# A change to a kernel

A Trainium2 kernel in Tile. Each change is traced through the code before it is run; then its result is given, and at the end why.

## The inputs

From the reference program:

~~~python
D_MODEL = 1024
BATCH = 1
SEQ = 256
DEPTH = 2
RMS_EPS = 1e-6
Q_BLOCK = 128
NEG_INF = -1e30
T5_BUCKETS = 32
T5_MAX_EXACT = T5_BUCKETS // 2
T5_MAX_DISTANCE = 1024
DIFF_HEADS = 4
DIFF_HEAD_DIM = 64
DIFF_QK_WIDTH = DIFF_HEADS * 2 * DIFF_HEAD_DIM
DIFF_V_WIDTH = DIFF_HEADS * 2 * DIFF_HEAD_DIM
MOBA_HEADS = 4
MOBA_HEAD_DIM = 128
MOBA_BLOCK = 256
MOBA_TOPK = 3
MOBA_Q_CHUNK = 32
MOBA_WIDTH = MOBA_HEADS * MOBA_HEAD_DIM
MLA_HEADS = 8
MLA_Q_RANK = 256
MLA_KV_RANK = 128
MLA_NOPE_DIM = 64
MLA_ROPE_DIM = 32
MLA_V_DIM = 64
MLA_WIDTH = MLA_HEADS * MLA_V_DIM
ROPE_THETA = 10000.0
N_BRANCH = 3
BRANCH_WIDTH = 512
N_BIAS_HEADS = DIFF_HEADS + MOBA_HEADS
D_FF = 4 * D_MODEL
IN_SPLITS = (DIFF_QK_WIDTH, DIFF_QK_WIDTH, DIFF_V_WIDTH,
             MOBA_WIDTH, MOBA_WIDTH, MOBA_WIDTH,
             MLA_Q_RANK, MLA_KV_RANK, MLA_ROPE_DIM,
             N_BRANCH * D_MODEL)
IN_OFFSETS = tuple(sum(IN_SPLITS[:i + 1]) for i in range(len(IN_SPLITS) - 1))
def setup_inputs(seed: int = 0) -> dict:
    key = jax.random.key(seed)
    ks = jax.random.split(key, 20)
    def nrm(k, shape, scale):
        return jax.random.normal(k, shape, jnp.float32) * scale
    x = nrm(ks[0], (BATCH, SEQ, D_MODEL), 1.0)
    offsets = jax.random.randint(ks[1], (BATCH, 1), 0, 4096, dtype=jnp.int32)
    positions = offsets + jnp.arange(SEQ, dtype=jnp.int32)[None, :]
    return {
        'x': x,
        'positions': positions,
        'rel_bias': nrm(ks[2], (T5_BUCKETS, N_BIAS_HEADS), 0.5),
        'norm_mix_pre': 1.0 + nrm(ks[3], (DEPTH, D_MODEL), 0.05),
        'norm_mix_post': 1.0 + nrm(ks[4], (DEPTH, D_MODEL), 0.05),
        'norm_mlp_pre': 1.0 + nrm(ks[5], (DEPTH, D_MODEL), 0.05),
        'norm_mlp_post': 1.0 + nrm(ks[6], (DEPTH, D_MODEL), 0.05),
        'w_in': nrm(ks[7], (DEPTH, D_MODEL, D_IN), D_MODEL ** -0.5),
        'diff_lambda': nrm(ks[8], (DEPTH, 4, DIFF_HEAD_DIM), 0.1),
        'diff_subln': 1.0 + nrm(ks[9], (DEPTH, 2 * DIFF_HEAD_DIM), 0.05),
        'mla_q_norm': 1.0 + nrm(ks[10], (DEPTH, MLA_Q_RANK), 0.05),
        'mla_w_uq': nrm(ks[11], (DEPTH, MLA_Q_RANK, MLA_HEADS * (MLA_NOPE_DIM + MLA_ROPE_DIM)), MLA_Q_RANK ** -0.5),
        'mla_kv_norm': 1.0 + nrm(ks[12], (DEPTH, MLA_KV_RANK), 0.05),
        'mla_w_ukv': nrm(ks[13], (DEPTH, MLA_KV_RANK, MLA_HEADS * (MLA_NOPE_DIM + MLA_V_DIM)), MLA_KV_RANK ** -0.5),
        'w_branch': nrm(ks[14], (DEPTH, N_BRANCH, BRANCH_WIDTH, D_MODEL), BRANCH_WIDTH ** -0.5),
        'w_out': nrm(ks[15], (DEPTH, D_MODEL, D_MODEL), D_MODEL ** -0.5),
        'w_up': nrm(ks[16], (DEPTH, D_MODEL, D_FF), D_MODEL ** -0.5),
        'w_down': nrm(ks[17], (DEPTH, D_FF, D_MODEL), D_FF ** -0.5),
    }
def setup_inputs(seed=0):
    import zlib
    import numpy as np
    out = dict(_drawn_inputs(seed))
    spreads = {}
    factors = {'mla_q_norm': 5.9, 'mla_kv_norm': 3.0}
    for name, (base, spread) in spreads.items():
        noise = np.random.default_rng([zlib.crc32(name.encode()), seed]).standard_normal(out[name].shape)
        drawn = base * np.exp(spread * noise) if base else spread * noise
        out[name] = __import__('jax').numpy.asarray(drawn.astype(out[name].dtype))
    for name, factor in factors.items():
        out[name] = (out[name] * factor).astype(out[name].dtype)
    return out
~~~

## The kernel

This version passes the check below. Parts that the changes do not touch are left out, as marked.

~~~python
import math
from contextlib import ExitStack
import concourse.bass as bass
import concourse.tile as tile
from concourse import mybir
from concourse.masks import make_identity
from concourse._compat import with_exitstack
F32 = mybir.dt.float32
BF16 = mybir.dt.bfloat16
F32R = mybir.dt.float32r
I32 = mybir.dt.int32
AF = mybir.ActivationFunctionType
OP = mybir.AluOpType
D = 1024
S = 256
DEPTH = 2
KT = D // 128
# ... lines 18 to 20 left out
OFF = dict(dq=0, dk=512, dv=1024, mq=1536, mk=2048, mv=2560, c=3072, g=3488)
# ... lines 22 to 25 left out
SIN_COEF = (1.0, -0.1666666716337204, 0.008333330973982811, -0.00019840845197904855,
            2.7524476990947733e-06, -2.3874981991411914e-08)
BUCKET_START = tuple(range(17)) + (21, 27, 35, 46, 59, 77, 99, 128, 166, 216)
@with_exitstack
def trunk(ctx: ExitStack, tc: tile.TileContext, x, positions, rel_bias, norm_mix_pre, norm_mix_post,
          norm_mlp_pre, norm_mlp_post, w_in, diff_lambda, diff_subln, mla_q_norm, mla_w_uq,
          mla_kv_norm, mla_w_ukv, w_branch, w_out, w_up, w_down, onehot, inv_freq, out):
    nc = tc.nc
    PSUM = bass.MemoryType.PSUM
    consts = ctx.enter_context(tc.tile_pool(name="consts", bufs=1))
    raws = ctx.enter_context(tc.tile_pool(name="raws", bufs=4))
    whi = ctx.enter_context(tc.tile_pool(name="whi", bufs=6))
# ... lines 38 to 45 stand in the diff
    p_acc = ctx.enter_context(tc.tile_pool(name="pacc", bufs=4, space=PSUM))
    p_mm = ctx.enter_context(tc.tile_pool(name="pmm", bufs=2, space=PSUM))
    p_tr = ctx.enter_context(tc.tile_pool(name="ptr", bufs=2, space=PSUM))
    def slab_tile(shape, name):
        return slab.tile(shape, F32, tag="slab", name=name)
    def slab_r(name):
# ... lines 52 to 59 stand in the diff
        return p_acc.tile([128, 512], F32, tag="acc", name=name)
    def mm_tile(name):
        return p_mm.tile([128, 512], F32, tag="mm", name=name)
    def tr_tile(name):
# ... lines 64 to 89 stand in the diff
        nc.scalar.activation(dst_hi, src, AF.Copy)
        nc.vector.tensor_tensor(dst_lo, src, dst_hi.bitcast(F32), op=OP.subtract)
    def chunk(src, nk, c, name, parts=None):
        n = nk * c
        raw = raws.tile([128, 1024], F32, tag="raw", name=f"raw_{name}")
        rv = raw[:, :n].rearrange("p (k c) -> p k c", k=nk)
        nc.sync.dma_start(rv, src)
        hi = whi.tile([128, 1024], F32R, tag="hi", name=f"hi_{name}")
        lo = wlo.tile([128, 1024], F32R, tag="lo", name=f"lo_{name}")
        if parts is None:
            split(hi[:, :n], lo[:, :n], raw[:, :n])
        else:
            at = 0
            for v in parts(raw):
                m = v.shape[1] * v.shape[2]
                o = [t[:, at:at + m].rearrange("p (a b) -> p a b", a=v.shape[1]) for t in (hi, lo)]
                split(o[0], o[1], v)
                at += m
        return [(hi[:, k * c:(k + 1) * c], lo[:, k * c:(k + 1) * c]) for k in range(nk)]
    def wslice(w2d, k0, nk, c0, c):
        return w2d[k0 * 128:(k0 + nk) * 128, c0:c0 + c].rearrange("(k p) c -> p k c", p=128)
    def load_t(w2d, c0, c, name, kts=KT):
        nk = 1024 // c
        r = []
        for k0 in range(0, kts, nk):
            r += chunk(wslice(w2d, k0, nk, c0, c), nk, c, f"{name}_{k0}")
        return r
    def load_f(w2d, c0, name, kts=KT):
        r = []
        for k0 in range(0, kts, 4):
            r += chunk(wslice(w2d, k0, 4, c0, 256), 4, 256, f"{name}_{k0}")
        return [[(h[:, b * 128:(b + 1) * 128], l[:, b * 128:(b + 1) * 128]) for h, l in r] for b in range(2)]
    def mm3(ps, stat, mov, first, last):
        (sh, sl), (mh, ml) = stat, mov
        nc.tensor.matmul(ps, sh, mh, start=first, stop=False)
        nc.tensor.matmul(ps, sh, ml, start=False, stop=False)
        nc.tensor.matmul(ps, sl, mh, start=False, stop=last)
    def mm_group(ps, stats, movs):
        n = len(stats)
        for i in range(n):
            mm3(ps, stats[i], movs[i], i == 0, i == n - 1)
    def toks(act, t):
        return [(h[:, t * 128:(t + 1) * 128], l[:, t * 128:(t + 1) * 128]) for h, l in act]
    def new_act(name):
# ... lines 134 to 157 stand in the diff
        tc.add_manual_dep(i.ins, before.ins.name,
                          mybir.DependencyInfo(mybir.DependencyClass.NoSync, mybir.DependencyReason.DATA),
                          reason="issue order of one engine")
    def load_post(w, l, before):
        t = slab_tile([128, D], "wpost")
        row = w[l]
# ... lines 164 to 170 stand in the diff
            nc.scalar.activation(junk, ps2[h][:], AF.Square, scale=1.0 / 32.0, accum_out=parts[:, h:h + 1])
            nc.vector.tensor_tensor(yw[:, h * 512:(h + 1) * 512], ps2[h][:],
                                    wpost[:, h * 512:(h + 1) * 512], op=OP.mult)
        v = small_tile("pnv", 1)
        nc.vector.tensor_scalar(v, parts[:, 0:1], parts[:, 1:2], EPS if eps_col is None else eps_col,
                                op0=OP.add, op1=OP.add)
        q = small_tile("pnq", 1)
# ... lines 178 to 184 stand in the diff
    rope_s = consts.tile([128, 2, 32], F32, name="rope_s")
# ... lines 186 to 198 stand in the diff
        scr = dram.tile([9, 384], F32, name="scr")
        nc.gpsimd.dma_start(scr, cb)
        a = scr[:]
        nc.gpsimd.dma_start(bias, bass.AP(tensor=a.tensor, offset=a.offset,
                                          ap=[[1, 128], [384, 9], [1, 256]]))
    def setup_rope():
        pi = consts.tile([128, 2], I32, name="posi")
        nc.gpsimd.dma_start(pi, positions.rearrange("o (t p) -> p (o t)", p=128))
        fr = consts.tile([128, 16], F32, name="freq")
        nc.gpsimd.dma_start(fr, bass.AP(tensor=inv_freq.tensor, offset=inv_freq.offset, ap=[[0, 128], [1, 16]]))
# ... lines 209 to 215 stand in the diff
            for j in range(2):
                V.tensor_scalar(ang[:, t, j, :], fr, pf[:, t:t + 1], None, op0=OP.mult)
        V.tensor_scalar(k[:, :, 0, :], ang[:, :, 0, :], 1.0 / math.pi, MAGIC, op0=OP.mult, op1=OP.add)
        V.tensor_scalar(k[:, :, 1, :], ang[:, :, 1, :], 1.0 / math.pi, 0.5, op0=OP.mult, op1=OP.add)
        V.tensor_scalar(k[:, :, 1, :], k[:, :, 1, :], MAGIC, None, op0=OP.add)
        V.tensor_scalar(k, k, MAGIC, None, op0=OP.subtract)
        V.tensor_scalar(d, k, 0.5, MAGIC, op0=OP.mult, op1=OP.add)
        V.tensor_scalar(d, d, MAGIC, 2.0, op0=OP.subtract, op1=OP.mult)
        V.tensor_tensor(d, k, d, op=OP.subtract)
        V.tensor_tensor(d, d, d, op=OP.mult)
        V.tensor_scalar(d, d, -2.0, 1.0, op0=OP.mult, op1=OP.add)
        V.tensor_scalar(k[:, :, 1, :], k[:, :, 1, :], 0.5, None, op0=OP.subtract)
        for c in PI_PARTS:
            V.scalar_tensor_tensor(ang, k, -c, ang, op0=OP.mult, op1=OP.add)
        V.tensor_tensor(z, ang, ang, op=OP.mult)
        V.tensor_scalar(y, z, SIN_COEF[5], SIN_COEF[4], op0=OP.mult, op1=OP.add)
        for c in SIN_COEF[3::-1]:
            V.tensor_tensor(y, y, z, op=OP.mult)
            V.tensor_scalar(y, y, c, None, op0=OP.add)
        V.tensor_tensor(y, y, ang, op=OP.mult)
        V.tensor_tensor(y, y, d, op=OP.mult)
        V.tensor_copy(rope_c[:, :, 0:16], y[:, :, 1, :])
        V.tensor_copy(rope_c[:, :, 16:32], y[:, :, 1, :])
# ... lines 239 to 249 stand in the diff
        nc.vector.tensor_reduce(dots, pv, axis=mybir.AxisListType.X, op=OP.add)
        nc.scalar.activation(dots, dots, AF.Exp)
        for l in range(DEPTH):
            li = 0.8 - 0.6 * math.exp(-0.3 * l)
            nc.vector.tensor_scalar(lam[:, l:l + 1], dots[:, 2 * l:2 * l + 1], dots[:, 2 * l + 1:2 * l + 2], li,
# ... lines 255 to 262 stand in the diff
            row = bias[:, brow, 0:c1 - c0]
            back = bass.AP(tensor=row.tensor, offset=row.offset + c1 - c0 - 1, ap=[row.ap[0], [-1, c1 - c0]])
            nc.vector.tensor_tensor_reduce(out=e[:, c0:c1], in0=ps[:, c0:c1], in1=back,
                                           scale=-1.0, scalar=3e38, op0=OP.add, op1=OP.min,
                                           accum_out=nm[:, qt:qt + 1])
            last_exp[0] = nc.scalar.activation(e[:, c0:c1], e[:, c0:c1], AF.Exp, bias=nm[:, qt:qt + 1],
                                               scale=-1.0, accum_out=sm[:, qt:qt + 1])
        return e, sm
    def scores(q, k):
        ps = acc_tile("sc")
        nc.tensor.matmul(ps[:, 0:128], q[:, 0:128], k[:, 0:128], start=True, stop=True)
        nc.tensor.matmul(ps[:, 128:384], q[:, 128:256], k, start=True, stop=True)
        return ps
    def transpose_p(p):
# ... lines 277 to 283 stand in the diff
        rs = small_tile("rs", 2, 6)
        nc.vector.reciprocal(rs, sm)
        nc.vector.tensor_scalar(e[:, 0:128], e[:, 0:128], rs[:, 0:1], None, op0=OP.mult)
        nc.vector.tensor_scalar(e[:, 128:384], e[:, 128:384], rs[:, 1:2], None, op0=OP.mult)
# ... lines 288 to 296 stand in the diff
        rr = small_tile("rr", 2, 2)
        epst = small_tile("epst", 2, 2)
        rb = consts.tile([128, 256], F32, tag="rb", name="rb", bufs=1)
        wc = []
        for k0 in range(0, KT, 2):
# ... lines 302 to 314 stand in the diff
        ckv = slab_r("ckv")
        rope = work.tile([128, 2, 9, 32], F32, tag="rope", name="rope", bufs=1)
        cns = []
        for t in range(2):
            pc = pcs[t]
            cs = small_tile("cs", 2)
            nc.scalar.activation(junk[:, 0:256], pc[:, 0:256], AF.Square, scale=1.0 / 16.0, accum_out=cs[:, 0:1])
            nc.scalar.activation(junk[:, 256:384], pc[:, 256:384], AF.Square, scale=128.0 ** -0.5,
                                 accum_out=cs[:, 1:2])
            cv = small_tile("cv", 2)
            nc.vector.tensor_scalar(cv, cs, epst[:, t:t + 1], None, op0=OP.add)
            cr = small_tile("cr", 2)
            rpow(cr, cv, 2)
            cn = prep_tile("cn", 384)
            nc.scalar.activation(cn[:, 0:256], pc[:, 0:256], AF.Copy, scale=cr[:, 0:1])
            nc.vector.tensor_scalar(cn[:, 256:384], pc[:, 256:384], cr[:, 1:2], None, op0=OP.mult)
            nc.vector.tensor_scalar(rope[:, t, 8, :], pc[:, 384:416], rr[:, t:t + 1], None, op0=OP.mult)
            cns.append(cn)
        prb = tr_tile("prb")
        for t in range(2):
            nc.tensor.transpose(prb[:, t * 128:(t + 1) * 128], rr[:, t:t + 1].to_broadcast([128, 128]), ident[:])
        nc.vector.tensor_copy(rb, prb[:, :256])
        rb2 = rb[:, None, :].to_broadcast([128, 2, 256])
        def v_proj(off, name):
            w = load_t(win, off, 512, f"{name}{l}")
            v = slab_tile([128, 2, 512], name)
            for t in range(2):
                ps = mm_tile(f"p{name}")
                mm_group(ps[:], toks(act, t), w)
                nc.scalar.activation(v[:, t, :], ps[:], AF.Copy, scale=rr[:, t:t + 1])
            return v
        def qk_proj(off_q, off_k, p, scale, name):
            r = slab_tile([128, 2, 2, 256], f"{name}{p}")
            for j, off in ((0, off_q), (1, off_k)):
                w = load_f(win, off + p * 256, f"{name}{l}{p}{j}")
                ps = mm_tile(f"p{name}")
                for b in range(2):
                    mm_group(ps[:, b * 256:(b + 1) * 256], w[b], act)
                nc.vector.scalar_tensor_tensor(r[:, j], ps.rearrange("p (b s) -> p b s", b=2),
                                               scale if j == 0 else 1.0, rb2, op0=OP.mult, op1=OP.mult)
            return r
        def latents():
            for t in range(2):
                cn = cns[t]
                p = tr_tile("pcn")
                for j in range(3):
                    nc.tensor.transpose(p[:, j * 128:(j + 1) * 128], cn[:, j * 128:(j + 1) * 128], ident[:])
                for j, (dst, b, col) in enumerate(((cq, 0, 32 + 2 * l), (cq, 1, 33 + 2 * l), (ckv, 0, 36 + l))):
                    hi = dst[:, 0, b, t * 128:(t + 1) * 128]
                    lo = dst[:, 1, b, t * 128:(t + 1) * 128]
                    src = p[:, j * 128:(j + 1) * 128]
                    nc.scalar.activation(hi, src, AF.Copy, scale=cols[:, col:col + 1])
                    nc.vector.scalar_tensor_tensor(lo, src, cols[:, col:col + 1], hi.bitcast(F32),
                                                   op0=OP.mult, op1=OP.subtract)
        dv = v_proj(OFF['dv'], "dv")
        dqk = [qk_proj(OFF['dq'], OFF['dk'], p, 0.125, "dqk") for p in range(2)]
        if l == 0:
            setup_bias()
            setup_lam()
            setup_rope()
        latents()
        o_a = []
        for p in range(2):
            ot = out_r(f"oa{p}")
# ... lines 379 to 388 stand in the diff
                nc.vector.scalar_tensor_tensor(ratio, ratio, lam[:, l:l + 1], s1, op0=OP.mult, op1=OP.mult)
                se = small_tile("se", 2)
                nc.gpsimd.tensor_tensor(se, s1, s1, op=OP.mult)
                nc.gpsimd.tensor_scalar(se, se, EPS, None, op0=OP.mult)
                for qt, sl in ((0, slice(0, 128)), (1, slice(128, 384))):
# ... lines 394 to 405 stand in the diff
                                         scale=128.0 ** -0.5, accum_out=ss[:, qt:qt + 1])
                nc.gpsimd.tensor_tensor(ss, ss, se, op=OP.add)
                sr = small_tile("sr", 2)
                rpow(sr, ss, 2)
# ... lines 410 to 416 stand in the diff
                nc.scalar.activation(hi, pt2[:, :256], AF.Copy, scale=subc[:, l:l + 1])
                nc.vector.scalar_tensor_tensor(lo, pt2[:, :256], subc[:, l:l + 1], hi.bitcast(F32),
                                               op0=OP.mult, op1=OP.subtract)
        mv = v_proj(OFF['mv'], "mv")
        mqk = [qk_proj(OFF['mq'], OFF['mk'], p, 128.0 ** -0.5, "mqk") for p in range(2)]
        o_b = []
# ... lines 423 to 437 stand in the diff
                        lambda raw: [raw[:, :768].rearrange("p (h c) -> p h c", c=96)[:, :, 0:64],
                                     raw[:, :768].rearrange("p (h c) -> p h c", c=96)[:, :, 64:96]])
        (ukv,) = chunk(mla_w_ukv[l].rearrange("p (o c) -> p o c", o=1), 1, 1024, f"ukv{l}",
                       lambda raw: [raw.rearrange("p (h c) -> p h c", c=128)[:, :, 0:64],
                                    raw.rearrange("p (h c) -> p h c", c=128)[:, :, 64:128]])
        acq = [(cq[:, 0, j, :], cq[:, 1, j, :]) for j in range(2)]
        akv = [(ckv[:, 0, 0, :], ckv[:, 1, 0, :])]
        sc = 96.0 ** -0.5
        lqk = {}
        def sub(pairs, c0, c):
            return [(h[:, c0:c0 + c], lo[:, c0:c0 + c]) for h, lo in pairs]
        prq = mm_tile("prq")
# ... lines 450 to 464 stand in the diff
            mm_group(pv[:], toks(akv, t), sub([ukv], 512, 512))
            nc.scalar.activation(vl[:, t, :], pv[:], AF.Copy)
        prt = tr_tile("prt")
# ... lines 468 to 477 stand in the diff
        nc.vector.tensor_copy(kr[:32], prk[:32, 0:256])
        o_c = []
        for p in range(2):
            g = p
            for par in range(2):
                lqk[g, par] = slab_tile([128, 2, 2, 256], f"lqk{g}{par}")
            pq = mm_tile("pqn")
            for j in range(2):
                mm_group(pq[:, j * 256:(j + 1) * 256], sub(uq, (2 * g + j) * 128, 128), acq)
            pk = mm_tile("pkn")
            for j in range(2):
                mm_group(pk[:, j * 256:(j + 1) * 256], sub([ukv], (2 * g + j) * 128, 128), akv)
            for par in range(2):
                qv = pq[par * 64:(par + 1) * 64].rearrange("p (j s) -> p j s", j=2)
                kv = pk[par * 64:(par + 1) * 64].rearrange("p (j s) -> p j s", j=2)
                nc.scalar.activation(lqk[g, par][0:64, 0], qv, AF.Copy, scale=sc)
                nc.vector.tensor_copy(lqk[g, par][0:64, 1], kv)
            for i in range(4):
                nc.vector.tensor_copy(lqk[g, i % 2][64:96, 0, i // 2, :],
                                      qr[32 * i:32 * i + 32, g * 256:(g + 1) * 256])
            for par in range(2):
# ... lines 499 to 523 stand in the diff
                for j in range(2):
# ... lines 525 to 541 stand in the diff
                    nc.gpsimd.tensor_tensor(m, m, r, op=OP.add)
            mv_ = m.rearrange("p (b s) -> p b s", b=2)
            nc.scalar.activation(mixed[d][:, 0], mv_, AF.Copy)
# ... lines 545 to 574 stand in the diff
        GN = D_FF // 512
        wu = w_up[l]
        us = {}
        relus = []
        def up(g):
            us[g] = [out_r(f"u{p}") for p in range(2)]
# ... lines 581 to 590 stand in the diff
                    for j in range(4):
                        nc.tensor.transpose(pt[:, j * 128:(j + 1) * 128], r[:, j * 128:(j + 1) * 128], ident[:])
                    for p in range(2):
                        hi = us[g][p][:, 0, :, t * 128:(t + 1) * 128]
                        lo = us[g][p][:, 1, :, t * 128:(t + 1) * 128]
# ... lines 596 to 609 stand in the diff
                nc.scalar.activation(hi, rv, AF.Square)
                nc.gpsimd.tensor_tensor(r, r, r, op=OP.mult)
                nc.vector.tensor_tensor(lo, rv, hi.bitcast(F32), op=OP.subtract)
        accs = []
        held = []
        wd = w_down[l]
        def down(g):
            if not accs:
                accs.extend([acc_tile(f"pd{t}{h}") for h in range(2)] for t in range(2))
            for j in range(4):
                k = g * 4 + j
                (w,) = chunk(wslice(wd, k, 1, 0, D), 1, D, f"wd{l}_{k}")
                a = (us[g][j // 2][:, 0, j % 2, :], us[g][j // 2][:, 1, j % 2, :])
                if g < GN - 1:
                    for t in range(2):
                        acc_rows(accs, a, w, k, t, k == 0, False)
                else:
                    held.append((k, w, a))
        up(0)
        nc.vector.tensor_tensor(ep, ms, ms, op=OP.mult)
        nc.vector.tensor_scalar(ep, ep, EPS, None, op0=OP.mult)
        wpost = load_post(norm_mlp_post, l, relus[0])
        for g in range(1, GN):
# ... lines 633 to 653 stand in the diff
def kernel(**inputs):
    import numpy as _np
    import concourse.bacc as _bacc
    import concourse.tile as _tile
    from concourse import mybir as _mybir
    from concourse.bass_utils import run_bass_kernel_spmd as _run
    onehot = _np.zeros((32, 256), _np.float32)
    for i in range(256):
        onehot[max(b for b, s in enumerate(BUCKET_START) if s <= i), i] = 1.0
    inv_freq = _np.float32(10000.0) ** (-_np.arange(16, dtype=_np.float32) * _np.float32(2.0) / _np.float32(32.0))
    nc = _bacc.Bacc("TRN2", target_bir_lowering=False, num_devices=1)
    arrays, args = {}, []
    for name in _INS + ['onehot', 'inv_freq']:
# ... lines 667 to 670 left out
        args.append(nc.dram_tensor(f"in_{name}_dram", a.shape, _mybir.dt.from_np(a.dtype), kind="ExternalInput").ap())
    args.append(nc.dram_tensor("out_0_dram", (1, S, D), F32, kind="ExternalOutput").ap())
# ... lines 673 to 676 left out
~~~

## The check

Each version is built for the chip and then run in the instruction-level simulator with its race detector on. The run must end, and the outputs must be finite and agree with the reference within bounds. A version can fail by a data race, a semaphore race, a deadlock, NaN or inf, wrong values, a read of memory that it has not written, or a refusal by the build. The simulator fills memory that was never written with NaN and refuses most reads of bytes that still belong to an earlier tile. Tile gives a tile its slot at its first write; tiles of one tag take their slots in the order in which the code first writes them, while other ready work may be reordered; a deadlock over slots is found when the kernel is built.

## Change 1, to the kernel above

~~~diff
--- before.py
+++ after.py
@@ -38,8 +38,8 @@
     wlo = ctx.enter_context(tc.tile_pool(name="wlo", bufs=6))
     slab = ctx.enter_context(tc.tile_pool(name="slab", bufs=14))
     souts = ctx.enter_context(tc.tile_pool(name="souts", bufs=6))
-    gpool = ctx.enter_context(tc.tile_pool(name="gates", bufs=8))
-    work = ctx.enter_context(tc.tile_pool(name="work", bufs=7))
+    gpool = ctx.enter_context(tc.tile_pool(name="gates", bufs=12))
+    work = ctx.enter_context(tc.tile_pool(name="work", bufs=1))
     prep = ctx.enter_context(tc.tile_pool(name="prep", bufs=3))
     small = ctx.enter_context(tc.tile_pool(name="small", bufs=4))
     dram = ctx.enter_context(tc.tile_pool(name="dram", bufs=1, space=bass.MemoryType.DRAM))
@@ -52,8 +52,8 @@
         return slab.tile([128, 2, 2, 256], F32R, tag="slab", name=name)
     def out_r(name):
         return souts.tile([128, 2, 2, 256], F32R, tag="souts", name=name)
-    def work_tile(name, n=512):
-        return work.tile([128, n], F32, tag="work", name=name)
+    def work_tile(name, tag, n, bufs):
+        return work.tile([128, n], F32, tag=tag, name=name, bufs=bufs)
     def prep_tile(name, n=512):
         return prep.tile([128, n], F32, tag="prep", name=name)
     def acc_tile(name):
@@ -64,26 +64,30 @@
         return p_tr.tile([128, 512], F32, tag="tr", name=name)
     def small_tile(name, n=2, bufs=4):
         return small.tile([128, n], F32, tag=name, name=name, bufs=bufs)
-    xs = [consts.tile([128, D], F32, name=f"x{t}") for t in range(2)]
-    for t in range(2):
-        nc.sync.dma_start(xs[t], x[0, t * 128:(t + 1) * 128, :])
+    n_rows = 16 + 16 + 4 + 2 + 2
+    rows0 = consts.tile([16, 128], F32, name="rows0")
+    rows1 = consts.tile([n_rows - 16, 128], F32, name="rows1")
+    nc.scalar.dma_start(rows0, norm_mix_pre.rearrange("l (k p) -> (l k) p", p=128))
     ident = consts.tile([128, 128], F32, name="ident")
     make_identity(nc, ident[:])
     halves = consts.tile([128, 8], F32, name="halves")
     nc.gpsimd.memset(halves, -0.5)
-    n_rows = 16 + 16 + 4 + 2 + 2
-    rows = consts.tile([n_rows, 128], F32, name="rows")
-    nc.scalar.dma_start(rows[0:16], norm_mix_pre.rearrange("l (k p) -> (l k) p", p=128))
-    nc.scalar.dma_start(rows[16:32], norm_mlp_pre.rearrange("l (k p) -> (l k) p", p=128))
-    nc.scalar.dma_start(rows[32:36], mla_q_norm.rearrange("l (k p) -> (l k) p", p=128))
-    nc.scalar.dma_start(rows[36:38], mla_kv_norm)
-    nc.scalar.dma_start(rows[38:40], diff_subln)
     junk = consts.tile([128, 512], BF16, name="junk")
+    x_keep = dram.tile([2, 128, D], F32, name="x_keep")
+    def load_x(t, src):
+        r = slab_tile([128, D], "x")
+        nc.sync.dma_start(r, src)
+        return r
+    def more_rows():
+        nc.scalar.dma_start(rows1[0:16], norm_mlp_pre.rearrange("l (k p) -> (l k) p", p=128))
+        nc.scalar.dma_start(rows1[16:20], mla_q_norm.rearrange("l (k p) -> (l k) p", p=128))
+        nc.scalar.dma_start(rows1[20:22], mla_kv_norm)
+        nc.scalar.dma_start(rows1[22:24], diff_subln)
     cols = consts.tile([128, n_rows], F32, name="cols")
-    def setup_cols():
-        p = tr_tile("pcols")
-        nc.tensor.transpose(p[:, :n_rows], rows[:], ident[:n_rows, :n_rows])
-        nc.vector.tensor_copy(cols, p[:, :n_rows])
+    def setup_cols(rows, at, n):
+        p = acc_tile("pcols")
+        nc.tensor.transpose(p[:, :n], rows[:], ident[:n, :n])
+        nc.vector.tensor_copy(cols[:, at:at + n], p[:, :n])
     def rpow(o, v, n):
         nc.gpsimd.tensor_tensor(o, v, halves[:, :n], op=OP.pow)
     def split(dst_hi, dst_lo, src):
@@ -134,24 +138,27 @@
         return [slab_r(f"{name}{p}") for p in range(4)]
     def act_views(tiles):
         return [(tiles[k // 2][:, 0, k % 2, :], tiles[k // 2][:, 1, k % 2, :]) for k in range(KT)]
-    def transpose_in(tiles, t, wcol):
+    def transpose_in(tiles, xt, t, wcol):
         for half in range(2):
             p = tr_tile("pin")
             for j in range(4):
                 k = half * 4 + j
-                nc.tensor.transpose(p[:, j * 128:(j + 1) * 128], xs[t][:, k * 128:(k + 1) * 128], ident[:])
+                nc.tensor.transpose(p[:, j * 128:(j + 1) * 128], xt[:, k * 128:(k + 1) * 128], ident[:])
+            f = prep_tile("xt")
             for j in range(4):
                 k = half * 4 + j
-                hi = tiles[k // 2][:, 0, k % 2, t * 128:(t + 1) * 128]
-                lo = tiles[k // 2][:, 1, k % 2, t * 128:(t + 1) * 128]
-                src = p[:, j * 128:(j + 1) * 128]
-                nc.scalar.activation(hi, src, AF.Copy, scale=cols[:, wcol + k:wcol + k + 1])
-                nc.vector.scalar_tensor_tensor(lo, src, cols[:, wcol + k:wcol + k + 1], hi.bitcast(F32),
-                                               op0=OP.mult, op1=OP.subtract)
-    def mean_square(t, ms):
+                nc.scalar.activation(f[:, j * 128:(j + 1) * 128], p[:, j * 128:(j + 1) * 128], AF.Copy,
+                                     scale=cols[:, wcol + k:wcol + k + 1])
+            for j in range(2):
+                h = tiles[half * 2 + j]
+                src = f[:, j * 256:(j + 1) * 256].rearrange("p (b s) -> p b s", b=2)
+                hi, lo = h[:, 0, :, t * 128:(t + 1) * 128], h[:, 1, :, t * 128:(t + 1) * 128]
+                nc.vector.tensor_copy(hi, src)
+                nc.vector.tensor_tensor(lo, src, hi.bitcast(F32), op=OP.subtract)
+    def mean_square(xt, ms):
         parts = small_tile("msp", 2)
         for h in range(2):
-            nc.scalar.activation(junk, xs[t][:, h * 512:(h + 1) * 512], AF.Square, scale=1.0 / 32.0,
+            nc.scalar.activation(junk, xt[:, h * 512:(h + 1) * 512], AF.Square, scale=1.0 / 32.0,
                                  accum_out=parts[:, h:h + 1])
         nc.vector.tensor_scalar(ms, parts[:, 0:1], parts[:, 1:2], EPS, op0=OP.add, op1=OP.add)
     def order_after(i, before):
@@ -164,7 +171,7 @@
         i = nc.scalar.dma_start(t, bass.AP(tensor=row.tensor, offset=row.offset, ap=[[0, 128], [1, D]]))
         order_after(i, before)
         return t
-    def post_norm(t, ps2, wpost, eps_col):
+    def post_norm(xt, ps2, wpost, eps_col):
         parts = small_tile("pnp", 2)
         yw = slab_tile([128, D], "yw")
         for h in range(2):
@@ -178,7 +185,7 @@
         rpow(q, v, 1)
         for h in range(2):
             s = slice(h * 512, (h + 1) * 512)
-            nc.vector.scalar_tensor_tensor(xs[t][:, s], yw[:, s], q[:, 0:1], xs[t][:, s],
+            nc.vector.scalar_tensor_tensor(xt[:, s], yw[:, s], q[:, 0:1], xt[:, s],
                                            op0=OP.mult, op1=OP.add)
     bias = consts.tile([128, 9, 256], F32, name="bias")
     rope_c = consts.tile([128, 2, 32], F32, name="rope_c")
@@ -186,13 +193,13 @@
     lam = consts.tile([128, DEPTH], F32, name="lam")
     subc = consts.tile([128, DEPTH], F32, name="subc")
     def setup_bias():
-        oh = work_tile("oh", 256)[:32]
+        oh = prep_tile("oh", 256)[:32]
         nc.gpsimd.dma_start(oh, onehot)
         tab = consts.tile([32, 8], F32, name="tab")
         nc.gpsimd.dma_start(tab, rel_bias)
         p = tr_tile("pbias")
         nc.tensor.matmul(p[:8, :256], tab[:], oh[:], start=True, stop=True)
-        cb = work_tile("cb", 384)[:9]
+        cb = prep_tile("cb", 384)[:9]
         nc.gpsimd.memset(cb[:, 0:127], NEG)
         nc.gpsimd.memset(cb[:, 127:384], 0.0)
         nc.vector.tensor_copy(cb[:8, 127:383], p[:8, :256])
@@ -209,7 +216,7 @@
         pf = consts.tile([128, 2], F32, name="posf")
         nc.vector.tensor_copy(pf, pi)
         def rt(name):
-            return work_tile(name, 64).rearrange("p (t j f) -> p t j f", t=2, j=2)
+            return consts.tile([128, 64], F32, name=name).rearrange("p (t j f) -> p t j f", t=2, j=2)
         ang, k, z, y, d = rt("ang"), rt("rk"), rt("rz"), rt("ry"), rt("rd")
         V = nc.vector
         for t in range(2):
@@ -239,11 +246,11 @@
         V.tensor_scalar(rope_s[:, :, 0:16], y[:, :, 0, :], -1.0, None, op0=OP.mult)
         V.tensor_copy(rope_s[:, :, 16:32], y[:, :, 0, :])
     def setup_lam():
-        lv = work_tile("lamv")
+        lv = prep_tile("lamv")
         nc.gpsimd.dma_start(lv, bass.AP(tensor=diff_lambda.tensor, offset=diff_lambda.offset,
                                         ap=[[0, 128], [1, DEPTH * 256]]))
         v4 = lv.rearrange("p (g two d) -> p g two d", two=2, d=64)
-        pr = work_tile("lamp", 256)
+        pr = prep_tile("lamp", 256)
         pv = pr.rearrange("p (g d) -> p g d", d=64)
         nc.vector.tensor_tensor(pv, v4[:, :, 0, :], v4[:, :, 1, :], op=OP.mult)
         dots = consts.tile([128, 2 * DEPTH], F32, name="dots")
@@ -255,8 +262,8 @@
                                     op0=OP.subtract, op1=OP.add)
             nc.vector.tensor_scalar(subc[:, l:l + 1], cols[:, 38 + l:39 + l], -(1.0 - li), None, op0=OP.mult)
     last_exp = [None]
-    def softmax(ps, brow, tag):
-        e = work_tile(f"e{tag}", 384)
+    def softmax(ps, brow):
+        e = work_tile("e", "e", 384, 6)
         nm = small_tile("nm", 2, 6)
         sm = small_tile("sm", 2, 6)
         for qt, (c0, c1) in enumerate(((0, 128), (128, 384))):
@@ -277,7 +284,7 @@
         ps = tr_tile("ppt")
         for j in range(3):
             nc.tensor.transpose(ps[:, j * 128:(j + 1) * 128], p[:, j * 128:(j + 1) * 128], ident[:])
-        pt = work_tile("pt", 384)
+        pt = work_tile("pt", "pt", 384, 2)
         nc.scalar.activation(pt, ps[:, :384], AF.Copy)
         return pt
     def normalize_p(e, sm):
@@ -288,9 +295,7 @@
     def av_f(ps, pt, v0, v1):
         nc.tensor.matmul(ps, v0, pt[:, 0:256], start=True, stop=False)
         nc.tensor.matmul(ps[:, 128:256], v1, pt[:, 256:384], start=False, stop=True)
-    tiles = new_act("h")
-    w_next = None
-    def mixer(l, tiles):
+    def mixer(l, xs, tiles):
         act = act_views(tiles)
         win = w_in[l]
         ms = small_tile("ms", 2, 2)
@@ -302,13 +307,13 @@
             wc += chunk(wslice(win, k0, 2, OFF['c'], CW), 2, CW, f"c{l}_{k0}")
         pcs = []
         for t in range(2):
-            transpose_in(tiles, t, l * KT)
             pc = mm_tile("pc")
             mm_group(pc[:, :CW], toks(act, t), wc)
             pcs.append(pc)
-            mean_square(t, ms[:, t:t + 1])
-            if l == 0 and t == 0:
-                pass
+            mean_square(xs[t], ms[:, t:t + 1])
+        if l == 0:
+            more_rows()
+            setup_cols(rows1, 16, n_rows - 16)
         rpow(rr, ms, 2)
         nc.vector.tensor_scalar(epst, ms, EPS, None, op0=OP.mult)
         cq = slab_r("cq")
@@ -379,10 +384,11 @@
             o_a.append(ot)
             for hh in range(2):
                 h = 2 * p + hh
-                es = []
+                es, pss = [], []
                 for c in range(2):
                     ps = scores(dqk[p][c * 64:(c + 1) * 64, 0, hh, :], dqk[p][c * 64:(c + 1) * 64, 1, hh, :])
-                    es.append(softmax(ps, h, c))
+                    pss.append(ps)
+                    es.append(softmax(ps, h))
                 (e1, s1), (e2, s2) = es
                 ratio = small_tile("ratio", 2)
                 nc.vector.reciprocal(ratio, s2)
@@ -394,12 +400,12 @@
                     nc.vector.scalar_tensor_tensor(e1[:, sl], e2[:, sl], ratio[:, qt:qt + 1], e1[:, sl],
                                                    op0=OP.mult, op1=OP.subtract)
                 pt = transpose_p(e1)
-                po = tr_tile("pod")
+                po = pss[0]
                 vs = slice(h * 128, (h + 1) * 128)
                 nc.tensor.matmul(po[:, 0:128], pt[:, 0:128], dv[:, 0, vs], start=True, stop=True)
                 nc.tensor.matmul(po[:, 128:256], pt[:, 128:256], dv[:, 0, vs], start=True, stop=False)
                 nc.tensor.matmul(po[:, 128:256], pt[:, 256:384], dv[:, 1, vs], start=False, stop=True)
-                os_ = work_tile("os", 256)
+                os_ = work_tile("os", "os", 256, 2)
                 ss = small_tile("ss", 2)
                 for qt in range(2):
                     nc.scalar.activation(os_[:, qt * 128:(qt + 1) * 128], po[:, qt * 128:(qt + 1) * 128], AF.Square,
@@ -410,7 +416,7 @@
                 for qt in range(2):
                     nc.vector.tensor_scalar(os_[:, qt * 128:(qt + 1) * 128], po[:, qt * 128:(qt + 1) * 128],
                                             sr[:, qt:qt + 1], None, op0=OP.mult)
-                pt2 = tr_tile("pot")
+                pt2 = pss[1]
                 for qt in range(2):
                     nc.tensor.transpose(pt2[:, qt * 128:(qt + 1) * 128], os_[:, qt * 128:(qt + 1) * 128], ident[:])
                 hi, lo = ot[:, 0, hh, :], ot[:, 1, hh, :]
@@ -423,15 +429,15 @@
         for p in range(2):
             ot = out_r(f"ob{p}")
             o_b.append(ot)
-            po = acc_tile("pob")
             for hh in range(2):
                 h = 2 * p + hh
-                e, sm = softmax(scores(mqk[p][:, 0, hh, :], mqk[p][:, 1, hh, :]), 4 + h, 0)
+                ps = scores(mqk[p][:, 0, hh, :], mqk[p][:, 1, hh, :])
+                e, sm = softmax(ps, 4 + h)
                 normalize_p(e, sm)
                 pt = transpose_p(e)
                 vs = slice(h * 128, (h + 1) * 128)
-                av_f(po[:, hh * 256:(hh + 1) * 256], pt, mv[:, 0, vs], mv[:, 1, vs])
-            split_out(ot, po)
+                av_f(ps[:, :256], pt, mv[:, 0, vs], mv[:, 1, vs])
+                split_out(ot, hh, ps)
         uq = []
         for k in range(2):
             uq += chunk(mla_w_uq[l][k * 128:(k + 1) * 128, :].rearrange("p (o c) -> p o c", o=1), 1, 768, f"uq{l}{k}",
@@ -450,15 +456,17 @@
         for t in range(2):
             mm_group(prq[:, t * 256:(t + 1) * 256], toks(acq, t), sub(uq, 512, 256))
         nc.scalar.activation(rope[:, :, 0:8, :], prq.rearrange("p (t h c) -> p t h c", t=2, c=32), AF.Copy)
-        rot = work.tile([128, 2, 9, 32], F32, tag="rot", name="rot", bufs=1)
+        rots = []
         for t in range(2):
             ca = rope_c[:, t, None, :].to_broadcast([128, 9, 32])
             s0 = rope_s[:, t, None, 0:16].to_broadcast([128, 9, 16])
             s1 = rope_s[:, t, None, 16:32].to_broadcast([128, 9, 16])
-            nc.gpsimd.tensor_tensor(rot[:, t, :, 0:16], rope[:, t, :, 16:32], s0, op=OP.mult)
-            nc.gpsimd.tensor_tensor(rot[:, t, :, 16:32], rope[:, t, :, 0:16], s1, op=OP.mult)
+            rot = prep_tile("rot", 288).rearrange("p (h c) -> p h c", c=32)
+            rots.append(rot)
+            nc.gpsimd.tensor_tensor(rot[:, :, 0:16], rope[:, t, :, 16:32], s0, op=OP.mult)
+            nc.gpsimd.tensor_tensor(rot[:, :, 16:32], rope[:, t, :, 0:16], s1, op=OP.mult)
             nc.gpsimd.tensor_tensor(rope[:, t], rope[:, t], ca, op=OP.mult)
-            nc.gpsimd.tensor_tensor(rot[:, t], rot[:, t], rope[:, t], op=OP.add)
+            nc.gpsimd.tensor_tensor(rot, rot, rope[:, t], op=OP.add)
         vl = slab_tile([128, 2, 512], "vl")
         for t in range(2):
             pv = mm_tile("pvl")
@@ -468,10 +476,10 @@
         for t in range(2):
             for g in range(2):
                 nc.tensor.transpose(prt[:, g * 256 + t * 128:g * 256 + (t + 1) * 128],
-                                    rot[:, t, 4 * g:4 * g + 4, :].rearrange("p h c -> p (h c)"), ident[:])
+                                    rots[t][:, 4 * g:4 * g + 4, :].rearrange("p h c -> p (h c)"), ident[:])
         prk = tr_tile("prk")
         for t in range(2):
-            nc.tensor.transpose(prk[:32, t * 128:(t + 1) * 128], rot[:, t, 8, :], ident[:])
+            nc.tensor.transpose(prk[:32, t * 128:(t + 1) * 128], rots[t][:, 8, :], ident[:])
         qr = prep_tile("qr")
         nc.scalar.activation(qr, prt[:], AF.Copy, scale=sc)
         kr = prep_tile("kr", 256)
@@ -499,25 +507,24 @@
                 nc.vector.tensor_copy(lqk[g, par][64:96, 1], kr[:32, None, 0:256].to_broadcast([32, 2, 256]))
             ot = out_r(f"oc{p}")
             o_c.append(ot)
-            po = acc_tile("poc")
             for hh in range(2):
-                pts = []
+                hs = []
                 for par in range(2):
-                    h = 4 * p + 2 * hh + par
                     qk = lqk[p, par]
-                    e, sm = softmax(scores(qk[0:96, 0, hh, :], qk[0:96, 1, hh, :]), 8, par)
+                    ps = scores(qk[0:96, 0, hh, :], qk[0:96, 1, hh, :])
+                    e, sm = softmax(ps, 8)
                     normalize_p(e, sm)
-                    pts.append((h, transpose_p(e)))
-                for par in range(2):
-                    h, pt = pts[par]
+                    hs.append((4 * p + 2 * hh + par, ps, e))
+                po = hs[0][1]
+                for par, (h, _, e) in enumerate(hs):
+                    pt = transpose_p(e)
                     vs = slice(h * 64, (h + 1) * 64)
-                    av_f(po[par * 64:(par + 1) * 64, hh * 256:(hh + 1) * 256], pt, vl[:, 0, vs], vl[:, 1, vs])
-            split_out(ot, po)
+                    av_f(po[par * 64:(par + 1) * 64, :256], pt, vl[:, 0, vs], vl[:, 1, vs])
+                split_out(ot, hh, po)
         sig_after = last_exp[0]
         branches = [[(o[j // 2][:, 0, j % 2, :], o[j // 2][:, 1, j % 2, :]) for j in range(4)] for o in (o_a, o_b, o_c)]
-        mixed = new_act("mixed")
+        gs = {}
         for d in range(4):
-            gs = []
             for b in range(3):
                 w = load_f(win, OFF['g'] + b * D + d * 256, f"g{l}{b}{d}")
                 pg = mm_tile("pg")
@@ -525,17 +532,19 @@
                     mm_group(pg[:, j * 256:(j + 1) * 256], w[j], act)
                 gt = gpool.tile([128, 2, 256], F32, tag="g", name="g")
                 nc.vector.tensor_tensor(gt, pg.rearrange("p (b s) -> p b s", b=2), rb2, op=OP.mult)
-                gs.append(gt)
+                gs[b, d] = gt
+        mixed = new_act("mixed")
+        for d in range(4):
             m = None
             for b in range(3):
-                i = nc.scalar.activation(gs[b][:], gs[b][:], AF.Sigmoid)
+                i = nc.scalar.activation(gs[b, d][:], gs[b, d][:], AF.Sigmoid)
                 order_after(i, sig_after)
                 w = load_f(w_branch[l, b], d * 256, f"br{l}{b}{d}", kts=4)
                 pb = acc_tile("pb")
                 for j in range(2):
                     mm_group(pb[:, j * 256:(j + 1) * 256], w[j], branches[b])
-                r = work_tile("br")
-                nc.vector.tensor_tensor(r, pb[:], gs[b].rearrange("p b s -> p (b s)"), op=OP.mult)
+                r = prep_tile("br")
+                nc.vector.tensor_tensor(r, pb[:], gs[b, d].rearrange("p b s -> p (b s)"), op=OP.mult)
                 if m is None:
                     m = r
                 else:
@@ -545,30 +554,33 @@
             nc.vector.tensor_tensor(mixed[d][:, 1], mv_, mixed[d][:, 0].bitcast(F32), op=OP.subtract)
         wpost = load_post(norm_mix_post, l, sig_after)
         mact = act_views(mixed)
-        out_proj(w_out[l], mact, KT, f"wo{l}", wpost, [None, None])
-    def split_out(ot, po):
-        v = po.rearrange("p (b s) -> p b s", b=2)
-        nc.scalar.activation(ot[:, 0], v, AF.Copy)
-        nc.vector.tensor_tensor(ot[:, 1], v, ot[:, 0].bitcast(F32), op=OP.subtract)
+        xs = [load_x(t, x[0, t * 128:(t + 1) * 128, :] if l == 0 else x_keep[t]) for t in range(2)]
+        return out_proj(l, w_out[l], mact, wpost, xs)
+    def split_out(ot, b, po):
+        nc.scalar.activation(ot[:, 0, b], po[:, :256], AF.Copy)
+        nc.vector.tensor_tensor(ot[:, 1, b], po[:, :256], ot[:, 0, b].bitcast(F32), op=OP.subtract)
     def acc_rows(accs, acts, w, k, t, first, last):
         for h in range(2):
             wh = (w[0][:, h * 512:(h + 1) * 512], w[1][:, h * 512:(h + 1) * 512])
             mm3(accs[t][h][:], toks([acts], t)[0], wh, first, last)
-    def out_proj(w2d, act, kts, name, wpost, eps_cols):
+    def out_proj(l, w2d, act, wpost, xs):
+        tiles = new_act("h2")
         accs = [[acc_tile(f"po{t}{h}") for h in range(2)] for t in range(2)]
         held = []
-        for k in range(kts):
-            (w,) = chunk(wslice(w2d, k, 1, 0, D), 1, D, f"{name}_{k}")
-            if k < kts - 4:
+        for k in range(KT):
+            (w,) = chunk(wslice(w2d, k, 1, 0, D), 1, D, f"wo{l}_{k}")
+            if k < KT - 4:
                 for t in range(2):
                     acc_rows(accs, act[k], w, k, t, k == 0, False)
             else:
                 held.append((k, w))
         for t in range(2):
             for k, w in held:
-                acc_rows(accs, act[k], w, k, t, False, k == kts - 1)
-            post_norm(t, accs[t], wpost, eps_cols[t])
-    def mlp(l, tiles):
+                acc_rows(accs, act[k], w, k, t, False, k == KT - 1)
+            post_norm(xs[t], accs[t], wpost, None)
+            transpose_in(tiles, xs[t], t, 16 + l * KT)
+        return xs, tiles
+    def mlp(l, xs, tiles):
         act = act_views(tiles)
         ms = small_tile("ms2", 2, 2)
         ep = small_tile("ep", 2, 2)
@@ -581,10 +593,9 @@
             if g == 0:
                 w = load_t(wu, 0, 512, f"up{l}")
                 for t in range(2):
-                    transpose_in(tiles, t, 16 + l * KT)
                     ps = mm_tile("pu")
                     mm_group(ps[:], toks(act, t), w)
-                    r = work_tile("r")
+                    r = prep_tile("r")
                     relus.append(nc.scalar.activation(r, ps[:], AF.Relu))
                     nc.gpsimd.tensor_tensor(r, r, r, op=OP.mult)
                     pt = tr_tile("put")
@@ -596,14 +607,14 @@
                         src = pt[:, p * 256:(p + 1) * 256].rearrange("p (b s) -> p b s", b=2)
                         nc.scalar.activation(hi, src, AF.Copy)
                         nc.vector.tensor_tensor(lo, src, hi.bitcast(F32), op=OP.subtract)
-                    mean_square(t, ms[:, t:t + 1])
+                    mean_square(xs[t], ms[:, t:t + 1])
                 return
             for p in range(2):
                 w = load_f(wu, g * 512 + p * 256, f"up{l}{g}{p}")
                 ps = mm_tile("pu")
                 for j in range(2):
                     mm_group(ps[:, j * 256:(j + 1) * 256], w[j], act)
-                r = work_tile("r")
+                r = prep_tile("r")
                 nc.scalar.activation(r, ps[:], AF.Relu)
                 rv = r.rearrange("p (b s) -> p b s", b=2)
                 hi, lo = us[g][p][:, 0], us[g][p][:, 1]
@@ -633,21 +644,26 @@
             up(g)
             down(g - 1)
         down(GN - 1)
+        nxt = new_act("h") if l + 1 < DEPTH else None
         for t in range(2):
             for k, w, a in held:
                 acc_rows(accs, a, w, k, t, False, k == D_FF // 128 - 1)
-            post_norm(t, accs[t], wpost, ep[:, t:t + 1])
-            if l == DEPTH - 1:
-                for h in range(2):
-                    nc.sync.dma_start(out[0, t * 128:(t + 1) * 128, h * 512:(h + 1) * 512],
-                                      xs[t][:, h * 512:(h + 1) * 512])
-    setup_cols()
+            post_norm(xs[t], accs[t], wpost, ep[:, t:t + 1])
+            dst = x_keep[t] if l + 1 < DEPTH else out[0, t * 128:(t + 1) * 128, :]
+            for h in range(2):
+                nc.sync.dma_start(dst[:, h * 512:(h + 1) * 512], xs[t][:, h * 512:(h + 1) * 512])
+            if l + 1 < DEPTH:
+                transpose_in(nxt, xs[t], t, (l + 1) * KT)
+        return xs, nxt
+    xs = [load_x(t, x[0, t * 128:(t + 1) * 128, :]) for t in range(2)]
+    tiles = new_act("h")
+    for t in range(2):
+        transpose_in(tiles, xs[t], t, 0)
+        if t == 0:
+            setup_cols(rows0, 0, 16)
     for l in range(DEPTH):
-        if l:
-            tiles = new_act("h")
-        mixer(l, tiles)
-        tiles = new_act("h2")
-        mlp(l, tiles)
+        xs, tiles = mixer(l, xs, tiles)
+        xs, tiles = mlp(l, xs, tiles)
 _INS = ['x', 'positions', 'rel_bias', 'norm_mix_pre', 'norm_mix_post', 'norm_mlp_pre', 'norm_mlp_post',
         'w_in', 'diff_lambda', 'diff_subln', 'mla_q_norm', 'mla_w_uq', 'mla_kv_norm', 'mla_w_ukv',
         'w_branch', 'w_out', 'w_up', 'w_down']
~~~

### Trace

1. The diff, in order.
 - Pools: `gates` goes from 8 to 12 buffers; `work` loses its shared tag for the tags `e` (6), `pt` (2) and `os` (2).
 - Start: `xs` leaves consts for slab tiles through `load_x`; `rows` splits into `rows0` [16,128] and `rows1` [24,128]; `x_keep` is a new DRAM tile; `setup_cols(rows, at, n)` writes a column range of `cols` through an `acc` bank.
 - `transpose_in` takes `xt`, writes the scaled value to a `prep` tile `f`, then splits it; `mean_square` and `post_norm` take `xt`.
 - Setup tiles `oh`, `cb`, `lamv`, `lamp` move to `prep`; the five rope temporaries move to consts.
 - Attention outputs reuse the score banks `pss[0]`, `pss[1]` and `ps`; `split_out` takes one half.
 - `rot` becomes two `prep` tiles; the gates are computed for all d first and kept in `gs[b, d]`.
 - `out_proj` and `mlp` produce the next transposed tiles; `mixer` reloads x; the driver at the bottom calls `transpose_in` and `setup_cols`.

2. Space per partition. `work` had 7 × 2048 = 14336 bytes and now has 6 × 1536 + 2 × 1536 + 2 × 1024 = 14336. `rot` gives back 2304, the rope temporaries add 1280, gates add 8192, `xs` gives back 8192, and the second rows tile adds 512. The listed growth is about −512 bytes, so space does not grow.

3. `rows1` and late columns. `n_rows` = 16+16+4+2+2 = 40, so `rows1` has 24 rows. The four DMAs write 0:16, 16:20, 20:22 and 22:24, which covers all 24. `setup_cols(rows1, 16, 24)` writes columns 16..39. Reads at 32+2l, 33+2l, 36+l and 38+l come in `latents` and `setup_lam`, later in the mixer; the MLP reads at 16+8l come later still. Those readers are served for both layers.

4. Early columns: who writes `cols[:, 0:8]` before its first read? The driver reads:
 `for t in range(2): transpose_in(tiles, xs[t], t, 0)`, then `if t == 0: setup_cols(rows0, 0, 16)`.
 Trip t=0: `transpose_in` with wcol=0, half=0 transposes four 128-column pieces of x into `p`, then issues `nc.scalar.activation(f[:, 0:128], p[:, 0:128], AF.Copy, scale=cols[:, 0:1])`, then columns 1, 2 and 3. Half=1 reads columns 4..7. Only after those eight activations does the code reach `setup_cols(rows0, 0, 16)`, whose `tensor_copy(cols[:, 0:16], p[:, :16])` is the first write of `cols` anywhere: the declaration only allocates, and the old `setup_cols()` ahead of the loop is removed.

5. Could scheduling move the copy ahead of those readers? Dependencies follow the traced order of accesses: the activation is recorded first, with no earlier writer, and the copy comes later as a write after a read. Reordering ready work cannot turn that into a read after write, since the copy must wait for the readers. Trip t=1 is properly after the copy and reads good columns. The first trip therefore reads eight unwritten scale columns on every legal schedule. `rows0` is loaded early, but its DMA fills `rows0`, not `cols`. The suspicion does not close.

6. Consequence downstream. The Trainium skill states that an ACTIVATE computes func(scale·in + bias), with scale possibly a per-partition pointer operand. Unwritten scale bytes are NaN in the simulator, so `f` would be NaN, then `tiles[...]` for tokens 0..127, then the `pc` matmul. The unwritten read itself precedes any such NaN reaching an output.

7. `prep` slots (3) around the setup. `cns` holds two, `cn` for t=0 and t=1, until `latents`. `oh` takes the third and is released by the bias matmul; `cb` follows and is released by its DMA to `scr`; `lamv` follows. `lamp` then needs a slot while `lamv` and both `cn` tiles are live. Is that a cycle? The transposes of `latents` read `cn` and need only `tr` slots; they need no later `prep` tile and nothing from `lamp`, so they are ready work that frees the `cn` slots. `rot` twice plus `qr` then fit in three, and `kr` follows once the transposes of `rots` are done. No cycle is shown.

8. Slab slots (14). The mixer peak is `tiles` 4, `cq` and `ckv` 2, `dv` 1, `dqk` 2, `mv` 1, `mqk` 2, `vl` 1 = 13 with `xs` already released after `mean_square`. At `out_proj`: `mixed` 4, `wpost` 1, `xs` 2, `h2` 4, `yw` up to 2 = 13. At the MLP tail: `xs` 2, `h2` 4, `wpost` 1, `nxt` 4, `yw` up to 2 = 13. It holds.

9. Reused score banks. `scores` writes columns 0:384 of one bank, and softmax consumes it into `e` before the output matmuls start at columns 0:256. In branch C, par=0 writes partitions 0..63 and par=1 writes 64..127. The Trainium skill's PSUM page says that a first matmul clears bits only over the bank and the quadrants it writes, so par=1's start leaves par=0's sums alone. Four `acc` slots cover two live tiles per head with room.

10. Gates and residual. Twelve `g` tiles per layer fit the 12 slots. `x_keep[t]` is written at the end of layer 0's MLP, and layer 1's `load_x` of it comes later in traced order. `xs` for layer 1's `mean_square` is the returned tile. No hazard is visible.

11. Weighing. One fault was found, and it is certain: the first eight scaled copies of `transpose_in` at t=0 read `cols` before anything writes it. It happens almost at the kernel's start, ahead of every other place examined. It could also surface as NaN, or as a build complaint about a tile with no slot, but the direct description is a read of memory never written.

Verdict before the run: it reads memory that it has not written, or goes out of bounds (chance of passing: 3 in 100).

### Result

The version read memory that it had not written, or went out of bounds.

~~~text
RuntimeError: Attempt to read data for sbuf tensor cols_108 (id: 11) accessed memory that's uninitialized
~~~

## Trying a fix

Step 4 found it: the message's `cols_108` is the tile `cols`, read as the scale operand of `transpose_in(tiles, xs[t], t, 0)` at t=0, before `setup_cols(rows0, 0, 16)` first writes it. The repair must record that write before the first call, so the setup belongs ahead of the loop.

~~~diff
--- before.py
+++ after.py
@@ -658,8 +658,7 @@
     xs = [load_x(t, x[0, t * 128:(t + 1) * 128, :]) for t in range(2)]
     tiles = new_act("h")
+    setup_cols(rows0, 0, 16)
     for t in range(2):
         transpose_in(tiles, xs[t], t, 0)
-        if t == 0:
-            setup_cols(rows0, 0, 16)
     for l in range(DEPTH):
         xs, tiles = mixer(l, xs, tiles)
~~~

All sixteen early columns are now written before either trip reads columns 0 to 7, and the copy becomes a producer on which the activations depend. The setup needs only `rows0`, `ident` and one of four `acc` slots, so no space is added. Columns 16 to 39 are still written in the mixer before their readers. The remaining risk is a fault hidden behind this one, chiefly in the three `prep` slots around `lamp`, where the ready transposes of `latents` should free both `cn` tiles. Chance of passing: 88 in 100.

The patched version passed the check.

The run confirms that a write of the early columns ahead of the loop is enough for this check; the patched version was not run on a chip. The patch cures the fault and adds only the order that the scale reads need: the transposes of `x` may still go before the copy. It gives up no part of the change. The code shows no other place to mend, since `setup_cols(rows1, 16, n_rows - 16)` already stands ahead of its readers.

## Why change 1 failed

The rule that decides the case is that memory must be written before it is read; it comes from the stated check. Before the change, the unconditional `setup_cols()` ahead of the layer loop kept it, because it filled every column of `cols` before the first `transpose_in`.

A chip would be harmed too (not run). The Trainium skill's ScalarE page has the instruction multiply by its scale operand, so leftover SBUF bytes would scale the first 128 tokens.

The trace in hindsight. The forecast before the first run was right, by the real cause. Step 4 decided it, and step 5 closed off reordering as a rescue. Step 8's mixer count is wrong, though its conclusion that the slots hold stands. It leaves the four `lqk` slab tiles out of its list, so 13 is not the mixer's peak: with them the list comes to 17, over the 14 slots, and it fits only because earlier tiles such as `dv` and `dqk` are released before the last `lqk` tiles are written. The reads at 16+8l that step 3 calls the MLP's now stand in `out_proj`, which is still later than the write. Recounted and right: step 2's total of −512 bytes, step 3's 24 rows, and step 8's other two sums of 13. Since the patched version passed and differs only in the moved call, the doubts about `prep` and `slab` slots in steps 7 and 8, the reused banks of step 9 and the `x_keep` reload of step 10 are settled for the checker. Step 11 named no second fault.

To carry over. When a change moves a setup call into a loop or makes it conditional, trace the first trip and check that every operand, scale columns included, has a writer earlier in code order than its first reader.
